# A change to a kernel

A Trainium2 kernel in Tile. Each change is traced through the code before it is run; then its result is given, and at the end why.

## The inputs

From the reference program:

~~~python
D_MODEL = 1024
BATCH = 1
SEQ = 512
DEPTH = 1
N_BRANCH = 4
BRANCH_WIDTH = 512
EPS = 1e-6
Q_BLOCK = 128
GM_GROUPS = 4
GM_CHUNK = 128
GM_GROUP_DIM = BRANCH_WIDTH // GM_GROUPS
DSA_HEADS = 4
DSA_HEAD_DIM = BRANCH_WIDTH // DSA_HEADS
DSA_LATENT = 128
IDX_HEADS = 4
IDX_DIM = 64
TOPK_MAX = 256
CONV_WIDTH = 3
FOX_HEADS = 4
FOX_HEAD_DIM = BRANCH_WIDTH // FOX_HEADS
W = BRANCH_WIDTH
IN_SPLITS = (
    W, W, W,
    W, DSA_LATENT, IDX_HEADS * IDX_DIM, IDX_DIM, IDX_HEADS, W,
    W, W, W, W,
    W, W, W, FOX_HEADS, W,
    N_BRANCH * D_MODEL,
)
IN_WIDTH = sum(IN_SPLITS)
kernel_name = "hybrid_parallel_gated_mixers"
_drawn_inputs = setup_inputs
def setup_inputs(seed: int = 0) -> dict:
    key = jax.random.key(seed)
    ks = jax.random.split(key, 16)
    f32 = jnp.float32
    nrm = lambda k, shp, sc: jax.random.normal(k, shp, f32) * sc
    return {
        'x': nrm(ks[0], (BATCH, SEQ, D_MODEL), 1.0),
        'norm_g': 1.0 + nrm(ks[1], (DEPTH, D_MODEL), 0.05),
        'w_in': nrm(ks[2], (DEPTH, D_MODEL, IN_WIDTH), D_MODEL ** -0.5),
        'gm_ln_g': 1.0 + nrm(ks[3], (DEPTH, W), 0.05),
        'gm_ln_b': nrm(ks[4], (DEPTH, W), 0.02),
        'gm_w_s': nrm(ks[5], (DEPTH, GM_GROUPS, GM_CHUNK, GM_CHUNK), GM_CHUNK ** -0.5),
        'gm_b_s': 1.0 + nrm(ks[6], (DEPTH, GM_GROUPS, GM_CHUNK), 0.1),
        'dsa_kv_g': 1.0 + nrm(ks[7], (DEPTH, DSA_LATENT), 0.05),
        'dsa_w_uk': nrm(ks[8], (DEPTH, DSA_HEADS, DSA_LATENT, DSA_HEAD_DIM), DSA_LATENT ** -0.5),
        'dsa_w_uv': nrm(ks[9], (DEPTH, DSA_HEADS, DSA_LATENT, DSA_HEAD_DIM), DSA_LATENT ** -0.5),
        'conv_w': nrm(ks[10], (DEPTH, CONV_WIDTH, W), CONV_WIDTH ** -0.5),
        'fox_b_f': jax.random.uniform(ks[11], (DEPTH, FOX_HEADS), f32, minval=1.0, maxval=4.0),
        'w_branch': nrm(ks[12], (DEPTH, N_BRANCH, W, D_MODEL), W ** -0.5),
        'w_out': nrm(ks[13], (DEPTH, D_MODEL, D_MODEL), 0.5 * D_MODEL ** -0.5),
        'final_g': 1.0 + nrm(ks[14], (D_MODEL,), 0.05),
    }
def setup_inputs(seed=0):
    import zlib
    import numpy as np
    out = dict(_drawn_inputs(seed))
    spreads = {}
    factors = {'gm_ln_g': 8.0, 'gm_ln_b': 51.332, 'gm_b_s': 3.536, 'dsa_kv_g': 8.0, 'fox_b_f': 29.088}
    for name, (base, spread) in spreads.items():
        noise = np.random.default_rng([zlib.crc32(name.encode()), seed]).standard_normal(out[name].shape)
        drawn = base * np.exp(spread * noise) if base else spread * noise
        out[name] = __import__('jax').numpy.asarray(drawn.astype(out[name].dtype))
    for name, factor in factors.items():
        out[name] = (out[name] * factor).astype(out[name].dtype)
    return out
~~~

## The kernel

This version passes the check below. Lines that stand in the diff are not repeated here, as marked.

~~~python
from contextlib import ExitStack
import concourse.bass as bass
import concourse.tile as tile
from concourse import mybir
from concourse.masks import make_identity
from concourse._compat import with_exitstack
F32 = mybir.dt.float32
F32R = mybir.dt.float32r
AF = mybir.ActivationFunctionType
ALU = mybir.AluOpType
AX = mybir.AxisListType
EPS = 1e-6
BIG = 1e30
TAKEN = -3e38
P = 128
S = 512
D = 1024
W = 512
NT = S // P
NK = D // P
NH = 4
TOPK = 128
A_U, A_V, A_Z = 0, 512, 1024
B_Q, B_C, B_QI, B_KI, B_WI, B_Z = 1536, 2048, 2176, 2432, 2496, 2500
C_B, C_C, C_X, C_Z = 3012, 3524, 4036, 4548
D_Q, D_K, D_V, D_F, D_Z = 5060, 5572, 6084, 6596, 6600
GATES = 7112
@with_exitstack
def hybrid_kernel(ctx: ExitStack, tc, x, norm_g, w_in, gm_ln_g, gm_ln_b, gm_w_s, gm_b_s,
                  dsa_kv_g, dsa_w_uk, dsa_w_uv, conv_w, fox_b_f, w_branch, w_out, final_g, out):
    nc = tc.nc
    x, w_in, out = x[0], w_in[0], out[0]
    PSUM = bass.MemoryType.PSUM
# ... lines 34 to 45 stand in the diff
        return sb.tile([P, cols], dtype, tag="tmp", name=name, bufs=9)
    def small(name, cols=1, bufs=4):
        return sb.tile([P, cols], F32, tag=name, name=name, bufs=bufs)
    def psum(name):
        return at.tile([P, S], F32, tag="at", name=name)
    def bcast_rows(src, n):
        return bass.AP(tensor=src.tensor, offset=src.offset, ap=[[0, P], [1, n]])
    def split(hi, lo, src, scale=None):
        if scale is None:
            nc.scalar.activation(hi, src, AF.Copy)
            nc.vector.tensor_tensor(lo, src, hi.bitcast(F32), op=ALU.subtract)
        else:
            nc.scalar.activation(hi, src, AF.Copy, scale=scale)
            nc.vector.scalar_tensor_tensor(lo, src, scale, hi.bitcast(F32),
                                           op0=ALU.mult, op1=ALU.subtract)
    def mm3(ps, lh, ll, rh, rl, start, stop):
        nc.tensor.matmul(ps, lh, rh, start=start, stop=False)
        nc.tensor.matmul(ps, lh, rl, start=False, stop=False)
        nc.tensor.matmul(ps, ll, rh, start=False, stop=stop)
    def rsqrt(dst, src, scale):
        v = small("rs_v")
        nc.vector.tensor_scalar(v, src, scale, EPS, op0=ALU.mult, op1=ALU.add)
        nc.gpsimd.tensor_tensor(dst, v, negh, op=ALU.pow)
    def raw_tile(shape, name):
        return wpool.tile(shape, F32, tag="raw", name=name, bufs=2)
    def load_w(col):
        raw = raw_tile([P, NK, 256], "raw")
        nc.sync.dma_start(raw, w_in[:, col:col + 256].rearrange("(k p) c -> p k c", p=P))
        return raw
    def wtiles(shape):
        return tuple(wpool.tile(shape, F32R, tag="w" + s, name="w" + s, bufs=4) for s in "hl")
    def unit(raw, s):
# ... lines 78 to 91 stand in the diff
        nc.sync.dma_start(raw, w[half * 512:(half + 1) * 512, cols].rearrange("(k p) c -> p k c", p=P))
        return raw
    def units_tm(w, cols):
        us = []
        for half in range(2):
            raw = load_tm(w, half, cols)
            for j in range(2):
                wh, wl = wtiles([P, 2, 512])
                split(wh, wl, raw[:, 2 * j:2 * j + 2, :])
                us.append((wh, wl))
        return us
    def term_tm(ps, ah, al, wh, wl, k):
# ... lines 104 to 137 stand in the diff
    nc.vector.memset(negh, -0.5)
    causal = const.tile([P, P], F32, name="causal")
    nc.gpsimd.memset(causal, 0.0)
    nc.gpsimd.affine_select(out=causal, in_=causal, compare_op=ALU.is_ge, fill=-BIG, base=0,
                            pattern=[[-1, P]], channel_multiplier=1)
    upf = tmp("upf")
    nc.gpsimd.memset(upf, 1.0)
# ... lines 145 to 156 stand in the diff
        nc.scalar.activation(xs, xt, AF.Square, accum_out=ss)
        rs = small("rs")
        rsqrt(rs, ss, 1.0 / D)
        nc.vector.scalar_tensor_tensor(xs, xt, rs, gB, op0=ALU.mult, op1=ALU.mult)
        for half in range(2):
            pt = at.tile([P, 4, P], F32, tag="at", name="pt")
            for j in range(4):
                k = half * 4 + j
# ... lines 165 to 177 stand in the diff
    bfB = const.tile([P, NH], F32, name="bfB")
    nc.gpsimd.dma_start(bfB, bcast_rows(fox_b_f, NH))
    gmp = big("gmp", F32)
    lgB, lbB, bsB, gw = (gmp[:, i, :] for i in range(4))
    nc.gpsimd.dma_start(lgB, bcast_rows(gm_ln_g, W))
# ... lines 183 to 249 stand in the diff
        ps = proj_fm(unit(rawq, u))
# ... lines 251 to 258 stand in the diff
    nc.scalar.activation(e_, na, AF.Exp)
    nc.vector.tensor_scalar(u_, e_, 1.0, None, op0=ALU.add)
    nc.scalar.activation(l_, u_, AF.Ln)
    nc.vector.tensor_scalar(d_, u_, 1.0, None, op0=ALU.subtract)
    nc.vector.tensor_scalar(z_, d_, 0.0, None, op0=ALU.is_equal)
    nc.vector.tensor_tensor(d_, d_, z_, op=ALU.add)
    nc.vector.reciprocal(d_, d_)
    nc.vector.tensor_tensor(d_, d_, e_, op=ALU.mult)
    nc.vector.tensor_tensor(l_, l_, d_, op=ALU.mult)
    nc.vector.tensor_tensor(z_, z_, e_, op=ALU.mult)
    nc.vector.tensor_tensor(l_, l_, z_, op=ALU.add)
    nc.vector.scalar_tensor_tensor(ls, f16, 0.0, l_, op0=ALU.min, op1=ALU.subtract)
# ... lines 271 to 276 stand in the diff
        for i in range(1, NT):
            n = (i + 1) * P
            sc = const.tile([P, n], F32, name="sc%d" % i)
            scs[i] = sc
            for h in range(NH):
                qih, qil = qis[h // 2]
                pp = slice((h % 2) * 64, (h % 2) * 64 + 64)
                ps = psum("dots")
                mm3(ps[:, :n], qih[pp, i * P:(i + 1) * P], qil[pp, i * P:(i + 1) * P],
# ... lines 286 to 377 stand in the diff
    gwt = sb.tile([P, NH, P], F32, tag="tmp", name="gwt", bufs=9)
# ... lines 379 to 393 stand in the diff
            mx = at.tile([P, NT, P], F32, tag="at", name="mx")
            gs = slice(g * P, (g + 1) * P)
            for c in range(NT):
                mm3(mx[:, c, :], vah[:, c, gs], val[:, c, gs], gwh[:, g, :], gwl[:, g, :],
# ... lines 398 to 454 stand in the diff
            kp = psum("kd_ps")
# ... lines 456 to 463 stand in the diff
        for s in range(2):
            ps = proj_fm(unit(rc, s))
# ... lines 466 to 548 stand in the diff
        xr = raw_tile([P, NT, 512], "xr")
        nc.sync.dma_start(xr, x[:, cs_].rearrange("(t p) c -> p t c", p=P))
        def contrib(ps, t, k):
            wh, wl = us[k // 2]
            mh, ml = mrg[k // 4]
# ... lines 554 to 565 stand in the diff
                    contrib(pss[t], t, k)
            for t in range(NT):
                finish(pss[t], t)
        else:
            fgB = raw_tile([P, D], "fgB")
            nc.sync.dma_start(fgB, bcast_rows(final_g, D))
            for t in range(NT):
                ps = mm.tile([P, S], F32, tag="mm", name="ps_o")
                for k in range(NK):
                    contrib(ps, t, k)
                finish(ps, t)
                ss = small("ss")
                nc.vector.tensor_tensor(ss, sq[:, t, 0:1], sq[:, t, 1:2], op=ALU.add)
# ... lines 579 to 585 stand in the diff
        'dsa_w_uv', 'conv_w', 'fox_b_f', 'w_branch', 'w_out', 'final_g']
_OUTS = [((1, 512, 1024), 'float32')]
def kernel(**inputs):
    import numpy as _np
    import concourse.bacc as _bacc
    import concourse.tile as _tile
    from concourse import mybir as _mybir
    from concourse.bass_utils import run_bass_kernel_spmd as _run
    nc = _bacc.Bacc("TRN2", target_bir_lowering=False, num_devices=1)
    arrays, args = {}, []
    for name in _INS:
        a = _np.ascontiguousarray(inputs[name])
        arrays[f"in_{name}_dram"] = a
        args.append(nc.dram_tensor(f"in_{name}_dram", a.shape, _mybir.dt.from_np(a.dtype), kind="ExternalInput").ap())
    for i, (shape, dtype) in enumerate(_OUTS):
        dt = _mybir.dt.from_np(_np.dtype(dtype))
        args.append(nc.dram_tensor(f"out_{i}_dram", shape, dt, kind="ExternalOutput").ap())
    with _tile.TileContext(nc) as tc:
        hybrid_kernel(tc, *args)
    r = _run(nc, [arrays], core_ids=[0])
    got = tuple(r.results[0][f"out_{i}_dram"] for i in range(len(_OUTS)))
    return got[0]
~~~

## The check

Each version is built for the chip and then run in the instruction-level simulator with its race detector on. The run must end, and the outputs must be finite and agree with the reference within bounds. A version can fail by a data race, a semaphore race, a deadlock, NaN or inf, wrong values, a read of memory that it has not written, or a refusal by the build. The simulator fills memory that was never written with NaN and refuses most reads of bytes that still belong to an earlier tile. Tile gives a tile its slot at its first write; tiles of one tag take their slots in the order in which the code first writes them, while other ready work may be reordered; a deadlock over slots is found when the kernel is built. The race detector takes semaphore waits and drains, with what follows from them, as order. Queue order serves between TensorE's matmuls and transposes, except in the row-tile case below; on another engine it does not order a compute instruction's write after an earlier compute instruction's read, whatever the distance. It also counts as data races, when nothing orders them, two engines on one PSUM bank and 32-partition quadrant, reads included; two matmuls from different row tiles of one tiling mode into one bank and quadrant; and two Pool instructions in which different Q7 cores both read or both write the same 16 partitions, the cores being counted from each operand's start partition. A wait on an engine's compute instruction covers its earlier compute instructions. Most reads of SBUF or PSUM bytes last written under another tensor's name are refused, padding included.

## Change 1, to the kernel above

~~~diff
--- before.py
+++ after.py
@@ -34,12 +34,14 @@
     const = ctx.enter_context(tc.tile_pool(name="const", bufs=1))
     wpool = ctx.enter_context(tc.tile_pool(name="wpool", bufs=1))
     sb = ctx.enter_context(tc.tile_pool(name="sb", bufs=1))
-    mm = ctx.enter_context(tc.tile_pool(name="mm", bufs=5, space=PSUM))
-    at = ctx.enter_context(tc.tile_pool(name="at", bufs=3, space=PSUM))
+    mm = ctx.enter_context(tc.tile_pool(name="mm", bufs=4, space=PSUM))
+    at = ctx.enter_context(tc.tile_pool(name="at", bufs=4, space=PSUM))
     def big(name, dtype=F32R, shape=(P, 4, 512)):
-        return sb.tile(list(shape), dtype, tag="big", name=name, bufs=10)
+        return sb.tile(list(shape), dtype, tag="big", name=name, bufs=8)
     def qk_tile(name, dtype=F32R, shape=(P, 4, 512)):
         return sb.tile(list(shape), dtype, tag="qk", name=name, bufs=2)
+    def pt_tile(name, dtype=F32R, shape=(P, 4, 512)):
+        return sb.tile(list(shape), dtype, tag="pt", name=name, bufs=2)
     def pair(name):
         return big(name + "h"), big(name + "l")
     def tmp(name, dtype=F32, cols=S):
@@ -78,14 +80,16 @@
         wh, wl = wtiles([P, NK, P])
         split(wh, wl, raw[:, :, s * P:(s + 1) * P])
         return wh, wl
-    def proj_fm(wu):
+    def proj_fm(wu, m=P):
         wh, wl = wu
         ps = mm.tile([P, S], F32, tag="mm", name="ps_fm")
         for k in range(NK):
-            nc.tensor.matmul(ps, wh[:, k, :], hh[:, k, :], start=(k == 0), stop=False)
-            nc.tensor.matmul(ps, wh[:, k, :], hl[:, k, :], start=False, stop=False)
+            nc.tensor.matmul(ps[:m], wh[:, k, :], hh[:, k, :], start=(k == 0), stop=False)
+            nc.tensor.matmul(ps[:m], wh[:, k, :], hl[:, k, :], start=False, stop=False)
+            if k == 4:
+                point()
         for k in range(NK):
-            nc.tensor.matmul(ps, wl[:, k, :], hh[:, k, :], start=False, stop=(k == NK - 1))
+            nc.tensor.matmul(ps[:m], wl[:, k, :], hh[:, k, :], start=False, stop=(k == NK - 1))
         return ps
     def load_tm(w, half, cols):
         raw = raw_tile([P, 4, 512], "rawt")
@@ -104,34 +108,31 @@
         nc.tensor.matmul(ps, ah, wh, start=(k == 0), stop=False)
         nc.tensor.matmul(ps, ah, wl, start=False, stop=False)
         nc.tensor.matmul(ps, al, wh, start=False, stop=(k == NK - 1))
-    queue = []
-    def step(n):
-        while n > 0 and queue:
+    topk_steps, attn_steps = [], []
+    rate = {"topk": 0, "attn": 0}
+    def step(q, n):
+        while n > 0 and q:
             try:
-                next(queue[0])
+                next(q[0])
                 n -= 1
             except StopIteration:
-                queue.pop(0)
-    def drain():
-        step(10 ** 6)
-    def sigmoid(ps, exp):
-        sg = tmp("sg")
-        if exp:
-            nc.scalar.activation(sg, ps, AF.Exp, scale=-1.0)
-            nc.gpsimd.tensor_scalar(sg, sg, 1.0, 1.0, op0=ALU.mult, op1=ALU.add)
-            nc.vector.reciprocal(sg, sg)
-        else:
-            nc.scalar.activation(sg, ps, AF.Sigmoid)
-        return sg
+                q.pop(0)
+    def point():
+        step(topk_steps, rate["topk"])
+        step(attn_steps, rate["attn"])
+    xts = [pt_tile("xt", F32, (P, 2, D)) for _ in range(2)]
+    xs2 = [qk_tile("xs", F32, (P, 2, D)) for _ in range(2)]
     gB = big("gB", F32, (P, D))
+    dvr = []
+    def load_x(t):
+        nc.sync.dma_start(xts[t // 2][:, t % 2, :], x[t * P:(t + 1) * P, :])
+    load_x(0)
     nc.scalar.dma_start(gB, bcast_rows(norm_g, D))
-    xts = [big("xt", F32, (P, 2, D)) for _ in range(2)]
-    for t in range(NT):
-        nc.sync.dma_start(xts[t // 2][:, t % 2, :], x[t * P:(t + 1) * P, :])
-        if t < 2:
-            if t == 0:
-                rawv = []
-            rawv.append(load_tm(w_in, t, slice(A_V, A_V + W)))
+    dvr.append(load_tm(w_in, 0, slice(D_V, D_V + W)))
+    load_x(1)
+    dvr.append(load_tm(w_in, 1, slice(D_V, D_V + W)))
+    load_x(2)
+    load_x(3)
     ident = const.tile([P, P], F32, name="ident")
     make_identity(nc, ident)
     negh = const.tile([P, 1], F32, name="negh")
@@ -145,12 +146,9 @@
     nc.gpsimd.affine_select(out=upf, in_=upf, compare_op=ALU.is_ge, fill=0.0, base=0,
                             pattern=[[1, S]], channel_multiplier=-1)
     up = const.tile([P, S], F32R, name="up")
-    nc.vector.tensor_copy(up, upf)
     hh = const.tile([P, NK, S], F32R, name="hh")
     hl = const.tile([P, NK, S], F32R, name="hl")
-    xs2 = [qk_tile("xs", F32, (P, 2, D)) for _ in range(2)]
-    va_w = []
-    for t in range(NT):
+    def norm_x(t):
         xt = xts[t // 2][:, t % 2, :]
         xs = xs2[t // 2][:, t % 2, :]
         ss = small("ss")
@@ -165,13 +163,20 @@
                 nc.tensor.transpose(pt[:, j, :], xs[:, k * P:(k + 1) * P], ident)
             split(hh[:, half * 4:half * 4 + 4, t * P:(t + 1) * P],
                   hl[:, half * 4:half * 4 + 4, t * P:(t + 1) * P], pt)
-        if t == 0:
-            for half in range(2):
-                wh, wl = pair("vaw")
-                for j in range(2):
-                    js = slice(2 * j, 2 * j + 2)
-                    split(wh[:, js, :], wl[:, js, :], rawv[half][:, js, :])
-                va_w.append((wh, wl))
+    dvw = []
+    def dv_half(half):
+        wh, wl = pair("dvw")
+        for j in range(2):
+            js = slice(2 * j, 2 * j + 2)
+            split(wh[:, js, :], wl[:, js, :], dvr[half][:, js, :])
+        dvw.append((wh, wl))
+    norm_x(0)
+    dv_half(0)
+    norm_x(1)
+    dv_half(1)
+    norm_x(2)
+    norm_x(3)
+    nc.vector.tensor_copy(up, upf)
     rows = tmp("rows", cols=P)[0:13, :]
     nc.gpsimd.dma_start(rows[0:12, :], conv_w[0].rearrange("j (t p) -> (j t) p", p=P))
     nc.gpsimd.dma_start(rows[12:13, :], dsa_kv_g)
@@ -183,67 +188,32 @@
     nc.gpsimd.dma_start(lbB, bcast_rows(gm_ln_b, W))
     nc.gpsimd.dma_start(bsB, bcast_rows(gm_b_s, W))
     nc.gpsimd.dma_start(gw.rearrange("t (g s) -> t g s", s=P), gm_w_s[0].rearrange("g t s -> t g s"))
-    vah, val = pair("va")
+    vfh, vfl = pair("vf")
     for t in range(NT):
-        ps = mm.tile([P, W], F32, tag="mm", name="ps_va")
+        ps = mm.tile([P, W], F32, tag="mm", name="ps_dv")
         ts_ = slice(t * P, (t + 1) * P)
         for k in range(NK):
-            wh, wl = va_w[k // 4]
+            wh, wl = dvw[k // 4]
             term_tm(ps, hh[:, k, ts_], hl[:, k, ts_], wh[:, k % 4, :], wl[:, k % 4, :], k)
-        st = small("st", 6)
-        nc.vector.bn_stats(out=st, in_=ps)
-        mv = small("mv", 2)
-        nc.vector.bn_aggr(out=mv, in_=st)
-        rs = small("rs")
-        rsqrt(rs, mv[:, 1:2], 1.0)
-        vn = tmp("vn")
-        nc.vector.tensor_scalar(vn, ps, mv[:, 0:1], rs, op0=ALU.subtract, op1=ALU.mult)
-        nc.gpsimd.tensor_tensor(vn, vn, lgB, op=ALU.mult)
-        nc.gpsimd.tensor_tensor(vn, vn, lbB, op=ALU.add)
-        split(vah[:, t, :], val[:, t, :], vn)
-    rawc = raw_tile([P, NK, 136], "rawc")
-    for c0, n, src in ((0, 128, B_C), (128, 4, B_WI), (132, 4, D_F)):
-        nc.sync.dma_start(rawc[:, :, c0:c0 + n],
+        split(vfh[:, t, :], vfl[:, t, :], ps)
+    rawc = raw_tile([P, NK, P], "rawc")
+    nc.sync.dma_start(rawc, w_in[:, B_C:B_C + P].rearrange("(k p) c -> p k c", p=P))
+    rawi = raw_tile([P, NK, 72], "rawi")
+    for c0, n, src in ((0, 68, B_KI), (68, 4, D_F)):
+        nc.sync.dma_start(rawi[:, :, c0:c0 + n],
                           w_in[:, src:src + n].rearrange("(k p) c -> p k c", p=P))
-    rawi = raw_tile([P, NK, 64], "rawi")
-    nc.sync.dma_start(rawi, w_in[:, B_KI:B_KI + 64].rearrange("(k p) c -> p k c", p=P))
-    wcs = []
-    for ks in (slice(0, 7), slice(7, 8)):
-        wh, wl = wtiles([P, ks.stop - ks.start, 136])
-        split(wh, wl, rawc[:, ks, :])
-        wcs += [(wh[:, k, :], wl[:, k, :]) for k in range(ks.stop - ks.start)]
-    prm_ps = psum("prm_ps")
-    nc.tensor.transpose(prm_ps[:, 0:13], rows, ident[0:13, 0:13])
-    prm = const.tile([P, 13], F32, name="prm")
-    nc.vector.tensor_copy(prm, prm_ps[:, 0:13])
-    kvg = prm[:, 12:13]
-    wi = const.tile([P, NT, NH], F32, name="wi")
-    fl = const.tile([P, NT, NH], F32, name="fl")
-    cts = psum("cts")
-    for t in range(NT):
-        ps = mm.tile([P, S], F32, tag="mm", name="ps_c")
-        ts_ = slice(t * P, (t + 1) * P)
-        for k in range(NK):
-            term_tm(ps[:, 0:136], hh[:, k, ts_], hl[:, k, ts_], *wcs[k], k)
-        nc.vector.tensor_copy(wi[:, t, :], ps[:, 128:132])
-        nc.vector.tensor_tensor(fl[:, t, :], ps[:, 132:136], bfB, op=ALU.add)
-        cs = tmp("cs", cols=P)
-        ss = small("ss")
-        nc.scalar.activation(cs, ps[:, 0:P], AF.Square, accum_out=ss)
-        rs = small("rs")
-        rsqrt(rs, ss, 1.0 / P)
-        nc.vector.tensor_scalar(cs, ps[:, 0:P], rs, None, op0=ALU.mult)
-        nc.tensor.transpose(cts[:, ts_], cs, ident)
-    cth = const.tile([P, S], F32R, name="cth")
-    ctl = const.tile([P, S], F32R, name="ctl")
-    split(cth, ctl, cts, kvg)
-    kq = [qk_tile("kq", shape=(P, 2, 2, S)) for _ in range(2)]
-    wh, wl = wtiles([P, NK, P])
-    src = rawi[:, :, None, :].to_broadcast([P, NK, 2, 64])
-    split(wh.rearrange("p k (r c) -> p k r c", r=2), wl.rearrange("p k (r c) -> p k r c", r=2), src)
-    ps = proj_fm((wh, wl))
+    ps_c = proj_fm(unit(rawc, 0))
+    wh, wl = wtiles([P, NK, 72])
+    split(wh, wl, rawi)
+    ps_i = proj_fm((wh, wl), 72)
+    kq = [big("kq", shape=(P, 2, 2, S)) for _ in range(2)]
     kih, kil = kq[0][:, 0, 0, :], kq[0][:, 0, 1, :]
-    split(kih, kil, ps)
+    wf = tmp("wf")
+    nc.vector.tensor_copy(wf[64:72, :], ps_i[64:72, :])
+    kf = tmp("kf")
+    nc.vector.tensor_copy(kf[0:64], ps_i[0:64])
+    nc.sync.dma_start(kf[64:128], kf[0:64])
+    split(kih, kil, kf)
     rawq = load_w(B_QI)
     qis = []
     for u in range(2):
@@ -251,8 +221,34 @@
         qih, qil = (kq[u][:, 1 - u, i, :] for i in range(2))
         split(qih, qil, ps)
         qis.append((qih, qil))
+        if u == 0:
+            sp = psum("sp")
+            nc.tensor.transpose(sp[:, 32:45], rows, ident[0:13, 0:13])
+            for t in range(NT):
+                nc.tensor.transpose(sp[:, 8 * t:8 * t + 8], wf[64:72, t * P:(t + 1) * P],
+                                    ident[64:72, 64:72])
+            prm = const.tile([P, 45], F32, name="prm")
+            nc.vector.tensor_copy(prm, sp[:, 0:45])
+            wif = prm[:, 0:32].rearrange("p (t c) -> p t c", c=8)
+            kvg = prm[:, 44:45]
+            sq = tmp("sq")
+            nc.scalar.activation(sq, ps_c, AF.Square)
+            sqh, sql = (tmp("sq" + s, F32R) for s in "hl")
+            split(sqh, sql, sq)
+            ms = psum("ms")
+            nc.tensor.matmul(ms, up[:, P:2 * P], sqh, start=True, stop=False)
+            nc.tensor.matmul(ms, up[:, P:2 * P], sql, start=False, stop=True)
+            nc.vector.tensor_scalar(sq, ms, 1.0 / P, EPS, op0=ALU.mult, op1=ALU.add)
+            rc = tmp("rc")
+            nc.gpsimd.tensor_tensor(rc, sq, negh.to_broadcast([P, S]), op=ALU.pow)
+            nc.vector.tensor_tensor(rc, ps_c, rc, op=ALU.mult)
+            cth = const.tile([P, S], F32R, name="cth")
+            ctl = const.tile([P, S], F32R, name="ctl")
+            split(cth, ctl, rc, kvg)
     def flat16(tl):
         return tl.rearrange("p t h -> p (t h)")
+    fl = const.tile([P, NT, NH], F32, name="fl")
+    nc.vector.tensor_tensor(fl, wif[:, :, 4:8], bfB[:, None, :].to_broadcast([P, NT, NH]), op=ALU.add)
     f16 = flat16(fl)
     na, e_, u_, d_, z_, l_, ls = (const.tile([P, 16], F32, name="ls%d" % i) for i in range(7))
     nc.vector.scalar_tensor_tensor(na, f16, -1.0, f16, op0=ALU.mult, op1=ALU.min)
@@ -271,6 +267,26 @@
     lsh = const.tile([P, NT, NH], F32R, name="lsh")
     lsl = const.tile([P, NT, NH], F32R, name="lsl")
     split(flat16(lsh), flat16(lsl), ls)
+    cq = const.tile([P, NT, NH], F32, name="cq")
+    def cum_q():
+        ps = psum("cq_ps")
+        for i in range(NT):
+            for j in range(i + 1):
+                u = up[:, 0:P] if j == i else up[:, P:2 * P]
+                for n, part in enumerate((lsh, lsl)):
+                    nc.tensor.matmul(ps[:, 4 * i:4 * i + 4], u, part[:, j, :],
+                                     start=(j == 0 and n == 0), stop=(j == i and n == 1))
+        nc.vector.tensor_copy(flat16(cq), ps[:, 0:16])
+    nb = {}
+    def neg_cum(h):
+        ps = psum("nb_ps")
+        for j in range(NT):
+            for n, part in enumerate((lsh, lsl)):
+                nc.tensor.matmul(ps[:, j * P:], part[:, j, h:h + 1].to_broadcast([P, P]),
+                                 up[:, 0:S - j * P], start=(j == 0 and n == 0),
+                                 stop=(j == NT - 1 and n == 1))
+        nb[h] = tmp("nb")
+        nc.scalar.activation(nb[h], ps, AF.Copy, scale=-1.0)
     msk = {0: causal}
     def scores_topk():
         scs = {}
@@ -286,92 +302,102 @@
                     kih[pp, :n], kil[pp, :n], True, True)
                 r = tmp("relu")
                 nc.scalar.activation(r[:, :n], ps[:, :n], AF.Relu, scale=0.0625)
+                w = wif[:, i, h:h + 1]
                 if h == 0:
-                    nc.vector.tensor_scalar(sc, r[:, :n], wi[:, i, h:h + 1], None, op0=ALU.mult)
+                    nc.vector.tensor_scalar(sc, r[:, :n], w, None, op0=ALU.mult)
                 else:
-                    nc.vector.scalar_tensor_tensor(sc, r[:, :n], wi[:, i, h:h + 1], sc,
-                                                   op0=ALU.mult, op1=ALU.add)
+                    nc.vector.scalar_tensor_tensor(sc, r[:, :n], w, sc, op0=ALU.mult, op1=ALU.add)
+                yield
             nc.gpsimd.affine_select(out=sc[:, i * P:], in_=sc[:, i * P:], compare_op=ALU.is_ge,
                                     fill=-BIG, base=0, pattern=[[-1, P]], channel_multiplier=1)
-            yield
         for r in range(TOPK // 8):
             for i in range(1, NT):
                 m8 = sb.tile([P, 8], F32, tag="m8%d" % i, name="m8", bufs=2)
                 nc.vector.max(out=m8, in_=scs[i])
                 nc.vector.match_replace(out=scs[i], in_to_replace=m8, in_values=scs[i],
                                         imm_value=TAKEN)
-            yield
+                if i != 2:
+                    yield
         for i in range(1, NT):
             nc.vector.tensor_scalar(scs[i], scs[i], -2e38, -BIG, op0=ALU.is_gt, op1=ALU.mult)
             msk[i] = scs[i]
         yield
-    par = vdh = vdl = None
-    def dsa_values():
-        nonlocal par, vdh, vdl
-        par = big("par")
-        for i, src in enumerate((dsa_w_uk, dsa_w_uv)):
-            u = tmp("u")
-            nc.gpsimd.dma_start(u.rearrange("l (h d) -> l h d", d=P), src[0].rearrange("h l d -> l h d"))
-            split(par[:, 2 * i, :], par[:, 2 * i + 1, :], u)
-        yield
-        vdh, vdl = pair("vd")
-        for t in range(NT):
-            ps = psum("vd_ps")
-            ts_ = slice(t * P, (t + 1) * P)
-            mm3(ps, cth[:, ts_], ctl[:, ts_], par[:, 2, :], par[:, 3, :], True, True)
-            split(vdh[:, t, :], vdl[:, t, :], ps)
+    def attention(qks, vh, vl, o, fox):
+        jobs = [(h, i) for h in range(NH) for i in range(NT)]
+        ls, pts = {}, {}
+        def logits(h, i):
+            qh, ql, kh, kl = (qks[h][:, j, :] for j in range(4))
+            n = (i + 1) * P
+            qs = slice(i * P, n)
+            ps = psum("lg")
+            mm3(ps[:, :n], qh[:, qs], ql[:, qs], kh[:, :n], kl[:, :n], True, True)
+            l = tmp("l")
+            if fox:
+                nc.vector.scalar_tensor_tensor(l[:, :n], ps[:, :n], cq[:, i, h:h + 1],
+                                               nb[h][:, :n], op0=ALU.add, op1=ALU.add)
+                nc.vector.tensor_tensor(l[:, qs], l[:, qs], causal, op=ALU.add)
+            else:
+                nc.vector.tensor_tensor(l[:, :n], ps[:, :n], msk[i], op=ALU.add)
+            nm = small("nm")
+            nc.vector.tensor_reduce(nm, l[:, :n], axis=AX.X, op=ALU.max, negate=True)
+            se = small("se")
+            nc.scalar.activation(l[:, :n], l[:, :n], AF.Exp, bias=nm, accum_out=se)
+            ri = small("ri")
+            nc.vector.reciprocal(ri, se)
+            nc.vector.tensor_scalar(l[:, :n], l[:, :n], ri, None, op0=ALU.mult)
+            ls[h, i] = l
+        def transposed(h, i):
+            n = (i + 1) * P
+            qs = slice(i * P, n)
+            if i == 0:
+                pts[h] = (pt_tile("pth"), pt_tile("ptl"))
+            l = ls.pop((h, i))
+            ps = psum("pt_ps")
+            for j in range(i + 1):
+                nc.tensor.transpose(ps[:, j * P:(j + 1) * P], l[:, j * P:(j + 1) * P], ident)
+            split(pts[h][0][:, 0:i + 1, qs], pts[h][1][:, 0:i + 1, qs],
+                  ps[:, :n].rearrange("p (j q) -> p j q", q=P))
+        def values(h):
+            pth, ptl = pts.pop(h)
+            ps = psum("po")
+            hs = slice(h * P, (h + 1) * P)
+            for j in range(NT):
+                js = slice(j * P, S)
+                mm3(ps[:, js], vh[:, j, hs], vl[:, j, hs], pth[:, j, js], ptl[:, j, js],
+                    j == 0, j == NT - 1)
+            nc.scalar.activation(o[:, h, :], ps, AF.Copy)
+        for s in range(len(jobs) + 3):
+            if s < len(jobs):
+                while jobs[s][0] not in qks:
+                    yield
+                logits(*jobs[s])
+            if 0 <= s - 2 < len(jobs):
+                transposed(*jobs[s - 2])
+            if s >= 3 and jobs[s - 3][1] == NT - 1:
+                values(jobs[s - 3][0])
             yield
-    accs = []
-    def gate_in(y, ct, z, o, exp):
-        sg = sigmoid(z, exp)
-        nc.gpsimd.tensor_tensor(sg, sg, o, op=ALU.mult)
-        v = tmp("y")
-        nc.vector.tensor_tensor(v, z, sg, op=ALU.mult)
-        split(y[0][:, ct, :], y[1][:, ct, :], v)
-    def gated(col, o, exp, steps):
-        y = pair("y")
-        for cp in range(2):
-            rz = load_w(col + cp * 256)
-            for s in range(2):
-                ct = 2 * cp + s
-                ps = proj_fm(unit(rz, s))
-                gate_in(y, ct, ps, o[:, ct, :], exp)
-                step(steps)
-        return y
-    def merge(n, y, exp, steps, first=False, last=None):
-        yh, yl = y
-        for dq in range(2):
-            rb = raw_tile([P, NH, 512], "rawb")
-            nc.sync.dma_start(rb, w_branch[0, n, :, dq * 512:(dq + 1) * 512]
-                              .rearrange("(k p) c -> p k c", p=P))
-            if first:
-                accs.append(big("acc", F32))
-            acc = accs[dq]
-            for dp in range(2):
-                rg = load_w(GATES + n * D + (2 * dq + dp) * 256)
-                bh, bl = wtiles([P, NH, 256])
-                split(bh, bl, rb[:, :, dp * 256:(dp + 1) * 256])
-                for s in range(2):
-                    dt = 2 * dp + s
-                    ps = proj_fm(unit(rg, s))
-                    sg = sigmoid(ps, exp)
-                    pb = psum("pb")
-                    cs_ = slice(s * P, (s + 1) * P)
-                    for k in range(NH):
-                        nc.tensor.matmul(pb, bh[:, k, cs_], yh[:, k, :], start=(k == 0), stop=False)
-                        nc.tensor.matmul(pb, bh[:, k, cs_], yl[:, k, :], start=False, stop=False)
-                    for k in range(NH):
-                        nc.tensor.matmul(pb, bl[:, k, cs_], yh[:, k, :], start=False,
-                                         stop=(k == NH - 1))
-                    if first:
-                        nc.vector.tensor_tensor(acc[:, dt, :], pb, sg, op=ALU.mult)
-                    else:
-                        nc.vector.tensor_tensor(sg, pb, sg, op=ALU.mult)
-                        nc.gpsimd.tensor_tensor(acc[:, dt, :], acc[:, dt, :], sg, op=ALU.add)
-                    if last is not None:
-                        mh, ml = last[dq]
-                        split(mh[:, dt, :], ml[:, dt, :], acc[:, dt, :])
-                    step(steps)
+    scale = float(P) ** -0.5
+    of = big("of", F32)
+    fqk, dqk = {}, {}
+    def fox_qk(hp):
+        rq = load_w(D_Q + hp * 256)
+        rk = load_w(D_K + hp * 256)
+        for s in range(2):
+            h = 2 * hp + s
+            neg_cum(h)
+            qk = qk_tile("qk")
+            ps = proj_fm(unit(rq, s))
+            split(qk[:, 0, :], qk[:, 1, :], ps, scale)
+            point()
+            ps = proj_fm(unit(rk, s))
+            split(qk[:, 2, :], qk[:, 3, :], ps)
+            fqk[h] = qk
+            point()
+    topk_steps.append(scores_topk())
+    rate["topk"] = 2
+    cum_q()
+    fox_qk(0)
+    attn_steps.append(attention(fqk, vfh, vfl, of, True))
     gps = at.tile([P, NH, P], F32, tag="at", name="gps")
     for g in range(NH):
         nc.tensor.transpose(gps[:, g, :], gw[:, g * P:(g + 1) * P], ident)
@@ -379,15 +405,33 @@
     nc.vector.tensor_copy(gwt, gps)
     nc.gpsimd.affine_select(out=gwt, in_=gwt, compare_op=ALU.is_ge, fill=0.0, base=0,
                             pattern=[[0, NH], [1, P]], channel_multiplier=-1)
-    gwh, gwl = (sb.tile([P, NH, P], F32R, tag="tmp", name="gw" + s, bufs=9) for s in "hl")
+    gws = big("gws", shape=(P, 2, NH, P))
+    gwh, gwl = gws[:, 0], gws[:, 1]
     split(gwh, gwl, gwt)
-    queue.append(scores_topk())
-    queue.append(dsa_values())
-    step(3)
-    y0 = pair("y")
-    for cp in range(2):
+    vah, val = pair("va")
+    us = units_tm(w_in, slice(A_V, A_V + W))
+    for t in range(NT):
+        ps = mm.tile([P, W], F32, tag="mm", name="ps_va")
+        ts_ = slice(t * P, (t + 1) * P)
+        for k in range(NK):
+            wh, wl = us[k // 2]
+            term_tm(ps, hh[:, k, ts_], hl[:, k, ts_], wh[:, k % 2, :], wl[:, k % 2, :], k)
+        st = small("st", 6)
+        nc.vector.bn_stats(out=st, in_=ps)
+        mv = small("mv", 2)
+        nc.vector.bn_aggr(out=mv, in_=st)
+        rs = small("rs")
+        rsqrt(rs, mv[:, 1:2], 1.0)
+        vn = tmp("vn")
+        nc.vector.tensor_scalar(vn, ps, mv[:, 0:1], rs, op0=ALU.subtract, op1=ALU.mult)
+        nc.gpsimd.tensor_tensor(vn, vn, lgB, op=ALU.mult)
+        nc.gpsimd.tensor_tensor(vn, vn, lbB, op=ALU.add)
+        split(vah[:, t, :], val[:, t, :], vn)
+        step(topk_steps, 2)
+        step(attn_steps, 1)
+    oa = big("oa", F32)
+    def mixed(cp):
         ru = load_w(A_U + cp * 256)
-        rz = load_w(A_Z + cp * 256)
         for s in range(2):
             g = 2 * cp + s
             ps = proj_fm(unit(ru, s))
@@ -398,57 +442,22 @@
                     True, True)
             t1 = sb.tile([P, NT, P], F32, tag="tmp", name="t1", bufs=9)
             nc.vector.tensor_tensor(t1, mx, bsB[:, None, gs].to_broadcast([P, NT, P]), op=ALU.add)
-            o = tmp("o")
-            nc.vector.tensor_tensor(o, ps, t1.rearrange("p c t -> p (c t)"), op=ALU.mult)
-            step(1)
-            gate_in(y0, g, proj_fm(unit(rz, s)), o, False)
-            step(1)
-    merge(0, y0, False, 2, first=True)
-    drain()
-    def attention(h, qk, vh, vl, o, fox):
-        qh, ql, kh, kl = (qk[:, i, :] for i in range(4))
-        pth, ptl = pair("pt")
-        for i in range(NT):
-            n = (i + 1) * P
-            qs = slice(i * P, n)
-            ps = psum("lg")
-            mm3(ps[:, :n], qh[:, qs], ql[:, qs], kh[:, :n], kl[:, :n], True, True)
-            l = tmp("l")
-            if fox:
-                nc.vector.scalar_tensor_tensor(l[:, :n], ps[:, :n], cq[:, i, h:h + 1],
-                                               nb[h][:, :n], op0=ALU.add, op1=ALU.add)
-                nc.gpsimd.tensor_tensor(l[:, qs], l[:, qs], causal, op=ALU.add)
-            else:
-                nc.vector.tensor_tensor(l[:, :n], ps[:, :n], msk[i], op=ALU.add)
-            nm = small("nm")
-            nc.vector.tensor_reduce(nm, l[:, :n], axis=AX.X, op=ALU.max, negate=True)
-            se = small("se")
-            nc.scalar.activation(l[:, :n], l[:, :n], AF.Exp, bias=nm, accum_out=se)
-            ri = small("ri")
-            nc.vector.reciprocal(ri, se)
-            nc.gpsimd.tensor_scalar(l[:, :n], l[:, :n], ri, 1.0, op0=ALU.mult, op1=ALU.mult)
-            yield
-            pt = psum("pt_ps")
-            for j in range(i + 1):
-                nc.tensor.transpose(pt[:, j * P:(j + 1) * P], l[:, j * P:(j + 1) * P], ident)
-            split(pth[:, 0:i + 1, qs], ptl[:, 0:i + 1, qs],
-                  pt[:, :n].rearrange("p (j q) -> p j q", q=P))
-        yield
-        po = psum("po")
-        hs = slice(h * P, (h + 1) * P)
-        for j in range(NT):
-            js = slice(j * P, S)
-            mm3(po[:, js], vh[:, j, hs], vl[:, j, hs], pth[:, j, js], ptl[:, j, js],
-                j == 0, j == NT - 1)
-        nc.scalar.activation(o[:, h, :], po, AF.Copy)
-        yield
-    scale = float(P) ** -0.5
-    od = big("od", F32)
-    y2 = pair("y")
-    for cp in range(2):
-        rq = load_w(B_Q + cp * 256)
+            nc.vector.tensor_tensor(oa[:, g, :], ps, t1.rearrange("p c t -> p (c t)"), op=ALU.mult)
+            point()
+    mixed(0)
+    rate["attn"] = 1
+    fox_qk(1)
+    mixed(1)
+    step(attn_steps, 100)
+    par = big("par")
+    for i, src in enumerate((dsa_w_uk, dsa_w_uv)):
+        u = tmp("u")
+        nc.gpsimd.dma_start(u.rearrange("l (h d) -> l h d", d=P), src[0].rearrange("h l d -> l h d"))
+        split(par[:, 2 * i, :], par[:, 2 * i + 1, :], u)
+    def dsa_qk(hp):
+        rq = load_w(B_Q + hp * 256)
         for s in range(2):
-            h = 2 * cp + s
+            h = 2 * hp + s
             qk = qk_tile("qk")
             ps = proj_fm(unit(rq, s))
             split(qk[:, 0, :], qk[:, 1, :], ps, scale)
@@ -456,8 +465,20 @@
             hs = slice(h * P, (h + 1) * P)
             mm3(kp, par[:, 0, hs], par[:, 1, hs], cth, ctl, True, True)
             split(qk[:, 2, :], qk[:, 3, :], kp)
-            step(2)
-            queue.append(attention(h, qk, vdh, vdl, od, False))
+            dqk[h] = qk
+            point()
+    dsa_qk(0)
+    vdh, vdl = pair("vd")
+    for t in range(NT):
+        ps = psum("vd_ps")
+        ts_ = slice(t * P, (t + 1) * P)
+        mm3(ps, cth[:, ts_], ctl[:, ts_], par[:, 2, :], par[:, 3, :], True, True)
+        split(vdh[:, t, :], vdl[:, t, :], ps)
+    step(topk_steps, 100)
+    od = big("od", F32)
+    attn_steps.append(attention(dqk, vdh, vdl, od, False))
+    oc = big("oc", F32)
+    def conv(cp):
         rc = load_w(C_C + cp * 256)
         rx = load_w(C_X + cp * 256)
         ccs, cvs = [], []
@@ -466,83 +487,93 @@
             cc = tmp("cc")
             nc.scalar.activation(cc, ps, AF.Copy)
             ccs.append(cc)
-            step(1)
+            point()
         for s in range(2):
             ct = 2 * cp + s
             ps = proj_fm(unit(rx, s))
             y = ccs[s]
             nc.vector.tensor_tensor(y, ps, y, op=ALU.mult)
             cv = tmp("cv")
-            nc.gpsimd.tensor_scalar(cv, y, prm[:, 8 + ct:9 + ct], 1.0, op0=ALU.mult, op1=ALU.mult)
+            pc = prm[:, 32:44]
+            nc.gpsimd.tensor_scalar(cv, y, pc[:, 8 + ct:9 + ct], 1.0, op0=ALU.mult, op1=ALU.mult)
             for j in (1, 0):
                 d = 2 - j
                 nc.vector.scalar_tensor_tensor(cv[:, d:], y[:, :S - d],
-                                               prm[:, 4 * j + ct:4 * j + ct + 1], cv[:, d:],
+                                               pc[:, 4 * j + ct:4 * j + ct + 1], cv[:, d:],
                                                op0=ALU.mult, op1=ALU.add)
             cvs.append(cv)
-            step(1)
+            point()
         rb = load_w(C_B + cp * 256)
-        rz = load_w(C_Z + cp * 256)
         for s in range(2):
             ps = proj_fm(unit(rb, s))
-            nc.vector.tensor_tensor(cvs[s], ps, cvs[s], op=ALU.mult)
-            step(1)
-        for s in range(2):
-            gate_in(y2, 2 * cp + s, proj_fm(unit(rz, s)), cvs[s], True)
-            step(1)
-    merge(2, y2, True, 2)
-    drain()
-    cq_ps = psum("cq_ps")
-    for i in range(NT):
-        for j in range(i + 1):
-            u = up[:, 0:P] if j == i else up[:, P:2 * P]
-            for n, part in enumerate((lsh, lsl)):
-                nc.tensor.matmul(cq_ps[:, 4 * i:4 * i + 4], u, part[:, j, :],
-                                 start=(j == 0 and n == 0), stop=(j == i and n == 1))
-    cq = const.tile([P, NT, NH], F32, name="cq")
-    nc.vector.tensor_copy(flat16(cq), cq_ps[:, 0:16])
-    nb = {}
-    def neg_cum(h):
-        ps = psum("nb_ps")
-        for j in range(NT):
-            for n, part in enumerate((lsh, lsl)):
-                nc.tensor.matmul(ps[:, j * P:], part[:, j, h:h + 1].to_broadcast([P, P]),
-                                 up[:, 0:S - j * P], start=(j == 0 and n == 0),
-                                 stop=(j == NT - 1 and n == 1))
-        nb[h] = tmp("nb")
-        nc.scalar.activation(nb[h], ps, AF.Copy, scale=-1.0)
-    us = units_tm(w_in, slice(D_V, D_V + W))
-    pss = [mm.tile([P, W], F32, tag="mm", name="ps_dv") for _ in range(NT)]
-    for k in range(NK):
-        wh, wl = us[k // 2]
-        for t in range(NT):
-            ts_ = slice(t * P, (t + 1) * P)
-            term_tm(pss[t], hh[:, k, ts_], hl[:, k, ts_], wh[:, k % 2, :], wl[:, k % 2, :], k)
-    vfh, vfl = pair("vf")
-    for t in range(NT):
-        split(vfh[:, t, :], vfl[:, t, :], pss[t])
-    of = big("of", F32)
-    for hp in range(2):
-        rq = load_w(D_Q + hp * 256)
-        rk = load_w(D_K + hp * 256)
-        for s in range(2):
-            h = 2 * hp + s
-            neg_cum(h)
-            qk = qk_tile("qk")
-            ps = proj_fm(unit(rq, s))
-            split(qk[:, 0, :], qk[:, 1, :], ps, scale)
-            step(1)
-            ps = proj_fm(unit(rk, s))
-            split(qk[:, 2, :], qk[:, 3, :], ps)
-            step(1)
-            queue.append(attention(h, qk, vfh, vfl, of, True))
-    y1 = gated(B_Z, od, True, 2)
-    merge(1, y1, True, 2)
-    drain()
-    y3 = gated(D_Z, of, False, 0)
+            nc.vector.tensor_tensor(oc[:, 2 * cp + s, :], ps, cvs[s], op=ALU.mult)
+            point()
+    conv(0)
+    dsa_qk(1)
+    conv(1)
+    step(attn_steps, 100)
+    def gated(col, o):
+        y = pair("y")
+        for cp in range(2):
+            rz = load_w(col + cp * 256)
+            for s in range(2):
+                ct = 2 * cp + s
+                ps = proj_fm(unit(rz, s))
+                sg = tmp("sg")
+                nc.scalar.activation(sg, ps, AF.Sigmoid)
+                nc.gpsimd.tensor_tensor(sg, sg, o[:, ct, :], op=ALU.mult)
+                v = tmp("y")
+                nc.vector.tensor_tensor(v, ps, sg, op=ALU.mult)
+                split(y[0][:, ct, :], y[1][:, ct, :], v)
+        return y
+    accs = []
+    def merge(n, y, first, last):
+        yh, yl = y
+        pend = []
+        def product():
+            sg, bh, bl, s, dt = pend.pop()
+            pb = psum("pb")
+            cs_ = slice(s * P, (s + 1) * P)
+            for k in range(NH):
+                nc.tensor.matmul(pb, bh[:, k, cs_], yh[:, k, :], start=(k == 0), stop=False)
+                nc.tensor.matmul(pb, bh[:, k, cs_], yl[:, k, :], start=False, stop=False)
+            for k in range(NH):
+                nc.tensor.matmul(pb, bl[:, k, cs_], yh[:, k, :], start=False, stop=(k == NH - 1))
+            acc = accs[dt // 4][:, dt % 4, :]
+            if first:
+                nc.vector.tensor_tensor(acc, pb, sg, op=ALU.mult)
+            else:
+                nc.vector.tensor_tensor(sg, pb, sg, op=ALU.mult)
+                nc.gpsimd.tensor_tensor(acc, acc, sg, op=ALU.add)
+            if last is not None:
+                mh, ml = last[dt // 4]
+                split(mh[:, dt % 4, :], ml[:, dt % 4, :], acc)
+        for dq in range(2):
+            rb = raw_tile([P, NH, 512], "rawb")
+            nc.sync.dma_start(rb, w_branch[0, n, :, dq * 512:(dq + 1) * 512]
+                              .rearrange("(k p) c -> p k c", p=P))
+            if first:
+                accs.append(big("acc", F32))
+            for dp in range(2):
+                rg = load_w(GATES + n * D + (2 * dq + dp) * 256)
+                bh, bl = wtiles([P, NH, 256])
+                split(bh, bl, rb[:, :, dp * 256:(dp + 1) * 256])
+                for s in range(2):
+                    ps = proj_fm(unit(rg, s))
+                    sg = tmp("sg")
+                    nc.scalar.activation(sg, ps, AF.Sigmoid)
+                    if pend:
+                        product()
+                    pend.append((sg, bh, bl, s, 4 * dq + 2 * dp + s))
+        product()
+    merge(2, gated(C_Z, oc), True, None)
+    merge(0, gated(A_Z, oa), False, None)
+    merge(3, gated(D_Z, of), False, None)
+    y1 = gated(B_Z, od)
     mrg = [pair("m") for _ in range(2)]
-    merge(3, y3, False, 0, last=mrg)
-    sq = const.tile([P, NT, 2], F32, name="sq")
+    merge(1, y1, False, mrg)
+    sq = const.tile([P, NT, 2], F32, name="sqs")
+    xo = [big("xo", F32, (P, 2, D)) for _ in range(2)]
     for half in range(2):
         cs_ = slice(half * 512, (half + 1) * 512)
         us = units_tm(w_out[0], cs_)
@@ -554,12 +585,11 @@
             ts_ = slice(t * P, (t + 1) * P)
             term_tm(ps, mh[:, k % 4, ts_], ml[:, k % 4, ts_], wh[:, k % 2, :], wl[:, k % 2, :], k)
         def finish(ps, t):
-            nc.vector.tensor_tensor(xs_[t // 2][:, t % 2, cs_], ps, xr[:, t, :], op=ALU.add)
+            y = xo[t // 2][:, t % 2, cs_]
+            nc.vector.tensor_tensor(y, ps, xr[:, t, :], op=ALU.add)
             junk = tmp("junk")
-            nc.scalar.activation(junk, xs_[t // 2][:, t % 2, cs_], AF.Square,
-                                 accum_out=sq[:, t, half:half + 1])
+            nc.scalar.activation(junk, y, AF.Square, accum_out=sq[:, t, half:half + 1])
         if half == 0:
-            xs_ = [big("xo", F32, (P, 2, D)) for _ in range(2)]
             pss = [mm.tile([P, S], F32, tag="mm", name="ps_o") for _ in range(NT)]
             for k in range(NK):
                 for t in range(NT):
@@ -579,7 +609,7 @@
                 rs = small("rs")
                 rsqrt(rs, ss, 1.0 / D)
                 ot = big("ot", F32, (P, D))
-                nc.vector.scalar_tensor_tensor(ot, xs_[t // 2][:, t % 2, :], rs, fgB,
+                nc.vector.scalar_tensor_tensor(ot, xo[t // 2][:, t % 2, :], rs, fgB,
                                                op0=ALU.mult, op1=ALU.mult)
                 nc.sync.dma_start(out[t * P:(t + 1) * P, :], ot)
 _INS = ['x', 'norm_g', 'w_in', 'gm_ln_g', 'gm_ln_b', 'gm_w_s', 'gm_b_s', 'dsa_kv_g', 'dsa_w_uk',
~~~

### Trace

1. The hunks in order.
 - Pools: `mm` 5 to 4 and `at` 3 to 4 banks; `big` 10 to 8 slots; new tag `pt` with 2.
 - `proj_fm` takes `m` and calls `point()` at k == 4. The queue splits into `topk_steps` and `attn_steps`.
 - x goes into `pt` slots, xs into `qk` slots. D_V is projected first, into `vf`.
 - C, WI and F become feature-major, as KI was: `ps_c`, `ps_i[:72]`, `wf`, `kf`, `sp`, `prm` [P,45], `ms`, `rc`.
 - `cum_q` and `neg_cum` move up; attention becomes one generator over 16 jobs.
 - `gws`, `oa`, `of`, `od`, `oc`, `gated`, `merge` and `xo` are rearranged.

2. Space. `big` loses 2 × 8 KiB and `pt` gains 2 × 8 KiB. `prm` grows by 128 bytes while `wi` goes. PSUM is 4 + 4 = 8 banks. No growth of weight.

3. `big` slots: does a first write find a slot among 8? gB 1, dvw 4, gmp 1, vf 2 make 8. kq (2) takes slots that gB and dvw leave after `norm_x(3)` and the vf matmuls. Then gmp, vf 2, kq 2, gws, va 2 make 8. oa is the next first write and needs kq's release: `fox_qk(0)` has 8 points at rate 2, so 16 topk steps against 12 dot yields, and the kq reads stand earlier in the code. With oa and of the count is 8 again. Later, par, vd, od, oc with oa and of make 7; acc 2 + y1 2 + mrg 4 make 8. Closed.

4. `pt`: at s = 6 `transposed(1,0)` precedes `values(0)`, whose reads free head 0's pair. Does that lock? `values(0)` needs the earlier pth writes, vf and an `at` bank, none of which depends on head 1's split. The split waits for PE; PE does not wait for it. No cycle.

5. `qk`, 2 slots: head 2 needs `logits(0,0..3)`, emitted by the four va steps (s = 0..3). Head 3 needs `logits(1,*)`, s = 4..7. The points in `fox_qk(1)` give s = 4, 5, 6, 7 before head 3 starts. For dsa, `conv(0)` supplies 12 points, and s stops at 8 until head 2 exists. Closed.

6. `tmp`, 9 slots. Around `sp` the live ones are rows, wf, kf, sq, sqh, sql, rc: 7. During conv: 2 cc, 2 cv, 3 l. During fox: up to two nb, three l, one relu, one gwt, one vn, one t1. Not above 9. The w tag in `merge`: old bh, new bh and one unit, 3 of 4. `mm` holds four `ps_o` at the end, exactly 4.

7. Values. `B_KI, 68` covers KI 64 and WI 4 (2432 to 2500), then D_F 4; `ps_i` rows 64..67 are wi and 68..71 are f. `wif[:, :, 4:8]` and `w = wif[:, i, h:h+1]` fit. `up[:, P:2*P]` is all ones, since column minus partition is at least 1, so `ms` is the column sum on every partition. `kf[64:128]` is filled by DMA before the split. conv's `pc` is columns 32..43 and kvg column 44, matching the 13 columns at 32..44.

8. Reads of unwritten bytes. wf is written and read only on 64..72. `sp[:, 0:45]` is written at 32..45 by rows and 0..32 by four transposes. All covered under those names.

9. The four transposes and the rows transpose share one bank. The lines are `nc.tensor.transpose(sp[:, 32:45], rows, ident[0:13, 0:13])` and `nc.tensor.transpose(sp[:, 8 * t:8 * t + 8], wf[64:72, ...], ident[64:72, 64:72])`. The first has K = 13 at partition 0, so a 32-row tile at row 0. The others have K = 8 at partition 64, a 32-row tile at row 64. Each output covers 128 partitions, all four quadrants of one 2 KiB bank. The Trainium skill's PSUM page says two TensorE writes from different row tiles of one tiling mode into one bank and quadrant collide, and that software must order them.

10. Is there an order? Tile gives two TensorE instructions queue order only, which does not serve across row tiles. The wf transposes wait for the DVE copy `wf[64:72] <- ps_i[64:72]`, which depends on the last matmul of `ps_i`, not on the rows transpose. The prm copy reads after both, too late. In code order the two stand side by side after the first B_QI projection, so no PE completion after the rows transpose is waited on before the first wf transpose.

11. Could the schedule close it? If the rows transpose were hoisted ahead of `ps_i`'s last matmul, the DVE wait on that matmul would cover it. `sp` needs an `at` bank after the eight pt tiles, and the rows DMA is early, so a PE gap would permit that. The vf, `ps_c`, `ps_i` and qi groups hold 96, 24, 24 and 24 matmuls in a row with weights prefetched, so PE has earlier work ready and code order is the likelier one. No printed line enforces the hoist.

12. Dots at pp 0..64 and 64..128: each has its own `dots` tile, so a bank is not shared by two live row tiles. A reused bank comes after the Relu read, which is a wait on PE. Closed.

13. Pool additions: the pow on `rc` uses 128 partitions on input and output, the same cores, and nothing touches PSUM. The Sigmoid, Square and Copy reads of PSUM are ScalarE's, legal.

14. Forecast: slots, values and coverage hold. The one open place is the bank of `sp`, written from row tiles 0 and 64 with only queue order between them. That race is expected to be met first, though a hoisted rows transpose would hide it.

Verdict before the run: it fails with a data race (chance of passing: 36 in 100).

### Result

The version failed with a data race.

~~~text
PsumBankConflict: PSUM bank conflict (core 0): PE WRITE(sp_424) and the earlier PE WRITE(sp_424) both use PSUM bank 4, partitions 0-31, and nothing orders them: the earlier instruction is PE instruction #201 and engine PE is only synchronized with PE instructions through #176. PSUM collision: two Tensor Engine matmuls from different row tiles (stationary operands at SBUF partitions 0 and 64, tiling mode 32x128) write the same PSUM bank quadrant (partitions 0-127 and 0-127) without ordering. The PE array runs different row tiles of one tiling mode concurrently; on trn2 this is NRT error 1004 (PSUM_COLLISION) at 4 or more fp32 columns per matmul and silently wrong sums at 1-2 columns.
Prior Instruction I-425 :  PE Matmult wait:S[DMASW0_49]>=16 out=[dt.float32@sp_424_set+32:[[512, 128], [1, 13]]] in=[dt.float32@ident_84_set:[[128, 13], [1, 13]], dt.float32@rows_199_set:[[128, 13], [1, 128]]] start_tensor_calc=True stop_tensor_calc=True is_transpose=True tile_size=(32, 128) tile_position=(0, 0) 
Current Instruction I-426 :  PE Matmult wait:S[DVE_49]>=32 out=[dt.float32@sp_424_set:[[512, 128], [1, 8]]] in=[dt.float32@ident_84_set+8256:[[128, 8], [1, 8]], dt.float32@wf_384_set+32768:[[512, 8], [1, 128]]] start_tensor_calc=True stop_tensor_calc=True is_transpose=True tile_size=(32, 128) tile_position=(64, 0) 
~~~

## Trying a fix

Steps 9 and 10 found this fault: I-425 is the `rows` transpose at tile (0, 0), I-426 the first `wf` transpose at (64, 0), both in bank 4 of `sp_424`, with PE synchronized only through #176. A separate bank for `rows` removes the shared target without needing a wait.

~~~diff
--- before.py
+++ after.py
@@ -224,10 +224,12 @@
         if u == 0:
             sp = psum("sp")
-            nc.tensor.transpose(sp[:, 32:45], rows, ident[0:13, 0:13])
+            rp = psum("rp")
+            nc.tensor.transpose(rp[:, 0:13], rows, ident[0:13, 0:13])
             for t in range(NT):
                 nc.tensor.transpose(sp[:, 8 * t:8 * t + 8], wf[64:72, t * P:(t + 1) * P],
                                     ident[64:72, 64:72])
             prm = const.tile([P, 45], F32, name="prm")
-            nc.vector.tensor_copy(prm, sp[:, 0:45])
+            nc.vector.tensor_copy(prm[:, 0:32], sp[:, 0:32])
+            nc.vector.tensor_copy(prm[:, 32:45], rp[:, 0:13])
             wif = prm[:, 0:32].rearrange("p (t c) -> p t c", c=8)
             kvg = prm[:, 44:45]
~~~

`rp` and `sp` are live together, so they hold different banks; the four `wf` transposes share row tile 64. Both copies fill all 45 columns of `prm`. The new tile takes one of the four `at` slots and waits on nothing later, so a slot deadlock is unlikely. The total stays at 8 banks. The main risk is a fault that this race hid in the rearranged attention or merges. Chance of passing: 80 in 100.

The patched version passed the check.

The pass confirms that separate banks cure the race: the collision is removed, not just the report, with no order added between the two kinds of transpose. It also shows that the build places `rp` among the four `at` slots. The patch gives up the shared bank and the single `prm` copy. No other printed place mixes row tiles in one PSUM tile. The patched version was not run on a chip.

## Why change 1 failed

Queue order does not serve between TensorE instructions from different row tiles of one tiling mode that write one bank and quadrant; software must order them. The rule stands in the message and in the Trainium skill's PSUM page.

Before the change the `rows` transpose wrote `prm_ps` alone, and `wi` and `fl` were read straight from `ps`, so no transpose from another row tile shared its bank.

A chip is open to harm: the skill page reports error 1004 at four or more fp32 columns per matmul, and these write 13 and 8.

The trace in hindsight. The forecast of a data race was right, and steps 9 and 10 decided it.

The slot counts of step 3 hold on a recount: `gB` 1, `dvw` 4, `gmp` 1 and `vf` 2 make 8, and later `par` 1, `vd` 2, `od` 1 and `oc` 1 with `oa` and `of` make 7.

The result settles step 11, which rested on a guess at the schedule: the `rows` transpose was not hoisted to where a wait would cover it. The pass of the patched version bears out steps 3 to 6: the build found no deadlock over slots, even with one more `at` tile.

To carry over. When a change packs small transposes or matmuls into one PSUM tile, compare the start partitions of their SBUF operands: different row tiles of one tiling mode writing one bank and quadrant need a real wait or an explicit drain between them, or separate banks.
